# A change to a kernel

A Trainium2 kernel in Tile for eight cores. Each change is traced through the code before it is run; then its result is given, and at the end why.

## The inputs

From the reference program:

~~~python
D_MODEL = 1024
BATCH = 1
SEQ = 2048
DEPTH = 2
HEAD_DIM = 64
MIX_WIDTH = D_MODEL
A_HEADS = MIX_WIDTH // 2 // HEAD_DIM
A_PATTERNS = ((128, 1), (512, 4), (2048, 16))
B_HEADS = MIX_WIDTH // 2 // (2 * HEAD_DIM)
C_HEADS = MIX_WIDTH // HEAD_DIM
C_KV_HEADS = C_HEADS // 4
C_HALF_WINDOW = 128
Q_BLOCK = 128
A_WIDTH = A_HEADS * HEAD_DIM
B_QK_WIDTH = B_HEADS * 2 * HEAD_DIM
B_V_WIDTH = B_HEADS * 2 * HEAD_DIM
EVEN_IN = 3 * A_WIDTH + 2 * B_QK_WIDTH + B_V_WIDTH + MIX_WIDTH
C_KV_WIDTH = C_KV_HEADS * HEAD_DIM
ODD_IN = MIX_WIDTH + 2 * C_KV_WIDTH + MIX_WIDTH
EPS = 1e-6
NEG_INF = -1e30
kernel_name = "hybrid_dilated_diff_swa_encoder"
_drawn_inputs = setup_float32
def setup_float32(seed: int = 0) -> dict:
    key = jax.random.key(0)
    ks = jax.random.split(key, 16)
    n_even = (DEPTH + 1) // 2
    n_odd = DEPTH // 2
    def nrm(k, shape, scale):
        return jax.random.normal(k, shape, jnp.float32) * scale
    return {
        "x": nrm(ks[0], (BATCH, SEQ, D_MODEL), 1.0),
        "c": nrm(ks[1], (BATCH, D_MODEL), 1.0),
        "ada_w": nrm(ks[2], (DEPTH, D_MODEL, 3 * D_MODEL), 0.5 * D_MODEL ** -0.5),
        "ada_b": nrm(ks[3], (DEPTH, 3 * D_MODEL), 0.02),
        "norm_g": 1.0 + nrm(ks[4], (DEPTH, D_MODEL), 0.05),
        "ab_w_in": nrm(ks[5], (n_even, D_MODEL, EVEN_IN), D_MODEL ** -0.5),
        "ab_w_out": nrm(ks[6], (n_even, MIX_WIDTH, D_MODEL), MIX_WIDTH ** -0.5),
        "diff_lq1": nrm(ks[7], (n_even, HEAD_DIM), 0.1),
        "diff_lk1": nrm(ks[8], (n_even, HEAD_DIM), 0.1),
        "diff_lq2": nrm(ks[9], (n_even, HEAD_DIM), 0.1),
        "diff_lk2": nrm(ks[10], (n_even, HEAD_DIM), 0.1),
        "diff_subln_g": 1.0 + nrm(ks[11], (n_even, 2 * HEAD_DIM), 0.05),
        "c_w_in": nrm(ks[12], (n_odd, D_MODEL, ODD_IN), D_MODEL ** -0.5),
        "c_w_out": nrm(ks[13], (n_odd, MIX_WIDTH, D_MODEL), MIX_WIDTH ** -0.5),
        "c_sink": nrm(ks[14], (n_odd, C_HEADS), 1.0),
        "final_g": 1.0 + nrm(ks[15], (D_MODEL,), 0.05),
    }
def setup_float32(seed=0):
    import zlib
    import numpy as np
    out = dict(_drawn_inputs(seed))
    spreads = {}
    factors = {'ada_b': 4.138,
     'norm_g': 5.104,
     'diff_lq1': 64.0,
     'diff_lk1': 64.0,
     'diff_lq2': 8.0,
     'diff_lk2': 8.0,
     'diff_subln_g': 8.0,
     'c_sink': 7.19}
    for name, (base, spread) in spreads.items():
        noise = np.random.default_rng([zlib.crc32(name.encode()), seed]).standard_normal(out[name].shape)
        drawn = base * np.exp(spread * noise) if base else spread * noise
        out[name] = __import__('jax').numpy.asarray(drawn.astype(out[name].dtype))
    for name, factor in factors.items():
        out[name] = (out[name] * factor).astype(out[name].dtype)
    return out
def setup_inputs():
    return {k: jnp.asarray(v).astype(jnp.bfloat16) for k, v in setup_float32(0).items()}
~~~

## The kernel

This version passes the check below. Parts that the changes do not touch are left out, as marked.

~~~python
import numpy as np
import concourse.bass as bass
from concourse import mybir
from concourse.kernels.custom_comms.mesh import (
    tile_mesh_allgather_device,
    tile_mesh_alltoall_device,
)
GROUPS = [list(range(8))]
F32 = mybir.dt.float32
F16 = mybir.dt.float16
BF16 = mybir.dt.bfloat16
I32 = mybir.dt.int32
# ... lines 13 to 16 left out
BIG = 1e30
def input_shard_spec():
    core = ("core_a", "core_b", "hbm")
    return {"ada_w": (None, None, core), "ada_b": (None, core)}
def core_table():
    t = np.zeros((8, 128, 8), np.float32)
    for p in range(8):
        sa = 2.0 ** -(p + 1)
        sb = 2.0 ** (-2.0 * (p // 2 + 1))
# ... lines 26 to 32 stand in the diff
C_SLOPES = [float(2.0 ** (-(h + 1) / 2.0)) for h in range(16)]
def c_table():
    t = np.zeros((128, 8), np.float32)
    for c in range(8):
        gp, r = c // 4, c % 4
        t[:64, c] = 0.125 / C_SLOPES[8 * gp + r]
        t[64:, c] = 0.125 / C_SLOPES[8 * gp + 4 + r]
    return t
def dist_b_table():
# ... lines 42 to 47 stand in the diff
    cols = []
    at = 0
    def add(key, n, base, half, mult, lo=0, hi=None):
        nonlocal at
        j = np.arange(n)[None, :]
        d = np.abs(p + base - j).astype(np.float32)
        d = np.where(d <= half, d * mult, BIG).astype(np.float32)
        d[:, :lo] = BIG
        if hi is not None:
            d[:, hi:] = BIG
# ... lines 58 to 60 left out
    for pi, mult in ((0, 1), (1, 4)):
        add((pi, "m"), 256, 64, 64, mult)
        add((pi, "f"), 256, 64, 64, mult, lo=64)
        add((pi, "l"), 256, 64, 64, mult, hi=192)
    add((2, "m"), 128, 0, 64, 16)
    add(("C", 0), 384, 128, 128, 1)
    add(("C", 1), 384, 128, 128, 1)
    return np.concatenate(cols, axis=1)
def kernel(tc, ins, outs):
    nc = tc.nc
    out = outs[0]
    pid = nc.partition_id()
    ctab_d = nc.inline_tensor(core_table(), name="core_tab")
    qtab_d = nc.inline_tensor(c_table(), name="q_tab")
# ... lines 75 to 80 stand in the diff
    od = nc.dram_tensor("oa_lin", [2048, 3, 66], F32)
    from contextlib import ExitStack
    es = ExitStack()
    const = es.enter_context(tc.tile_pool(name="const", bufs=1))
# ... lines 85 to 93 stand in the diff
        if flip[0]:
            nc.vector.tensor_copy(out_ap, in_ap)
        else:
            nc.scalar.copy(out_ap, in_ap)
    cT = const.tile([128, 8], BF16, name="cT")
# ... lines 99 to 106 stand in the diff
    nc.scalar.dma_start(idf[:], id_d[:, :])
    qtab = const.tile([128, 8], F32, name="qtab")
    nc.scalar.dma_start(qtab[:], qtab_d[:, :])
    ng = const.tile([128, 2, 8], BF16, name="ng")
    for l in range(2):
        nc.scalar.dma_start(ng[:, l, :], ins["norm_g"][l].rearrange("(k p) -> p k", p=128))
    id16 = const.tile([128, 128], F16, name="id16")
    nc.vector.tensor_copy(id16[:], idf[:])
    idb = const.tile([128, 128], BF16, name="idb")
    nc.vector.tensor_copy(idb[:], idf[:])
    onesf = const.tile([128, 128], F32, name="onesf")
    nc.vector.memset(onesf[:], 1.0)
    mhalf = const.tile([128, 16], F32, name="mhalf")
    nc.gpsimd.memset(mhalf[:], -0.5)
    x_t = [None] * 4
    def load_x(rg, gate_src=None):
        xt4 = work.tile([128, 4, 1024], BF16, name="xt4", tag="Sb")
        if gate_src is not None:
            nc.vector.tensor_copy(xt4[0:1, 0, 0:1], gate_src)
        nc.sync.dma_start(xt4[:], ins["x"][0, rg * 512:(rg + 1) * 512, :].rearrange("(t p) d -> p t d", p=128))
        x_t[rg] = xt4
    load_x(0)
    w0 = ins["ab_w_in"][0].rearrange("(k p) n -> p k n", p=128)
    wr = big.tile([128, 8, 448], BF16, name="wr", tag="wr")
    WR = ((0, (pid * 64, 64)), (64, (pid * 64 + 1536, 64)), (128, (pid * 64 + 512, 64)), (192, (pid * 64 + 2048, 64)), (256, (pid * 64 + 1024, 64)), (320, ((pid // 2) * 128 + 2560, 128)))
    def load_wr(i):
        o, (c0, n) = WR[i]
        nc.sync.dma_start(wr[:, :, o:o + n], w0[:, :, bass.ds(c0, n)])
    for i in range(3):
        load_wr(i)
    cth = const.tile([128, 8], F32, name="cth")
    nc.scalar.activation(cth[:], cT[:], AF.Tanh, scale=0.5)
    nc.vector.tensor_scalar(cth[:], cth[:], 1.0, 0.5, ALU.add, ALU.mult)
    nc.vector.tensor_tensor(cth[:], cth[:], cT[:], ALU.mult)
# ... lines 141 to 175 stand in the diff
        load_wr(i)
    load_x(1, mrow0[0:1, 0:1])
    xT = big.tile([128, 8, 2048], BF16, name="xT", tag="hT")
    ss = const.tile([128, 16], F32, name="ss")
    rstd = const.tile([128, 16], F32, name="rstd")
    rb = big.tile([128, 2048], F32, name="rb", tag="rb")
    def rstd_from(dst, src, n, scale):
        nc.vector.tensor_scalar(dst, src, scale, EPS, ALU.mult, ALU.add)
        nc.gpsimd.tensor_tensor(dst, dst, mhalf[:, 0:n], ALU.pow)
    def x_stage(rg):
# ... lines 186 to 192 stand in the diff
                nc.vector.tensor_tensor_reduce(junk[:], xt4[:, jx, :], xt4[:, jx, :], 1.0, 0.0, ALU.mult, ALU.add, ss[:, t:t + 1])
        rstd_from(rstd[:, rg * 4:rg * 4 + 4], ss[:, rg * 4:rg * 4 + 4], 4, 1.0 / 1024)
        dgf = work.tile([128, 4, 128], F32, name="dgf", tag="SbA")
        nc.gpsimd.tensor_tensor(dgf[:], idf[:].unsqueeze(1).to_broadcast([128, 4, 128]), rstd[:, rg * 4:rg * 4 + 4].unsqueeze(2).to_broadcast([128, 4, 128]), ALU.mult)
        for c2 in range(4):
            tp = psT.tile([128, 1024], BF16, name="T")
            for cc in range(2):
                for jx in range(4):
                    c = c2 * 2 + cc
                    nc.tensor.transpose(tp[:, cc * 512 + jx * 128:cc * 512 + (jx + 1) * 128], xt4[:, jx, c * 128:(c + 1) * 128], idb[:])
            evac(xT[:, c2 * 2:c2 * 2 + 2, rg * 512:(rg + 1) * 512], tp[:].rearrange("p (a b) -> p a b", a=2))
        rp = psO.tile([128, 512], F32, name="o")
        nc.tensor.matmul(rp[:], lhsT=onesf[:], rhs=dgf[:].rearrange("p a b -> p (a b)"), start=True, stop=True)
        evac(rb[:, rg * 512:(rg + 1) * 512], rp[:])
    x_stage(0)
    load_x(2)
    mod_use(0, mall0)
    wm = big.tile([128, 8, 448], F16, name="wm", tag="wm")
    for k in range(8):
        if k % 2 == 0:
            nc.vector.tensor_scalar(wm[:, k, :], wr[:, k, :], modA[:, 0, k:k + 1], None, ALU.mult)
# ... lines 214 to 222 stand in the diff
        for k in range(8):
            nc.tensor.matmul(bp[:, 2 * m:2 * m + 2], lhsT=wr[:, k, m * 128:(m + 1) * 128], rhs=Bhl[:, k, :], start=(k == 0), stop=(k == 7))
    bqk = const.tile([128, 2], F32, name="bqk")
    bps = const.tile([128, 4], F32, name="bps")
    nc.vector.tensor_copy(bps[:], bp[:, 0:4])
    nc.vector.tensor_tensor(bqk[:], bps[:].rearrange("p (a b) -> p a b", b=2)[:, :, 0], bps[:].rearrange("p (a b) -> p a b", b=2)[:, :, 1], ALU.add)
    nc.vector.tensor_scalar(bqk[:, 0:1], bqk[:, 0:1], ctab[:, 2:3], None, ALU.mult)
    bvp = psO.tile([128, 512], F32, name="o")
    for k in range(8):
        for e in range(2):
            nc.tensor.matmul(bvp[:, 0:192], lhsT=Bbc[:, k * 2 + e, :], rhs=wr[:, k, 256:448], start=(k == 0 and e == 0), stop=(k == 7 and e == 1))
    bv = const.tile([128, 192], F32, name="bv")
    nc.vector.tensor_copy(bv[:], bvp[:, 0:192])
    qT = big.tile([128, 2048], F16, name="qT", tag="t7")
# ... lines 237 to 243 stand in the diff
        for m in range(2):
            for k in range(8):
                nc.tensor.matmul(pq[:, m * 512:(m + 1) * 512], lhsT=wm[:, k, m * 128:(m + 1) * 128], rhs=xT[:, k, rs], start=(k == 0), stop=(k == 7))
        qk = work.tile([128, 1024], F32, name="qk", tag="SbA")
        for m in range(2):
            nc.vector.tensor_tensor(qk[:, m * 512:(m + 1) * 512], pq[:, m * 512:(m + 1) * 512], rb[:, rs], ALU.mult)
        nc.scalar.activation(qT[:, rs], qk[:, 0:512], AF.Identity, bias=bqk[:, 0:1], scale=ctab[:, 2:3])
        nc.scalar.activation(kT[:, 256 + rg * 512:256 + (rg + 1) * 512], qk[:, 512:1024], AF.Identity, bias=bqk[:, 1:2])
        for j2 in range(2):
            pv = psO.tile([128, 512], F32, name="o")
            for jj in range(2):
                t = rg * 4 + j2 * 2 + jj
                for k in range(8):
# ... lines 257 to 278 stand in the diff
        return bands[:, at:at + n]
    dA = {k: bandap(k) for k in BAND_COLS if k[0] != "C"}
    dC = [bandap(("C", j)) for j in range(2)]
# ... lines 282 to 295 stand in the diff
    nc.sync.dma_start(vdA[0:256, :].rearrange("(p a) d -> p (a d)", p=128), zt[:])
    nc.sync.dma_start(vdA[2304:2560, :].rearrange("(p a) d -> p (a d)", p=128), zt[:])
    nc.sync.dma_start(vdA[256:2304, :].rearrange("(t p) d -> p t d", p=128), vsb[:, :, 0:64])
    vas = big.tile([128, 53, 64], F16, name="vas", tag="wr")
    va1 = vas[:, 0:17, :]
# ... lines 301 to 304 left out
        nc.sync.dma_start(va2[:, r, :, :], vdA[0:2560, :].rearrange("(t p r) d -> p r t d", p=128, r=4)[:, r, :, :])
    nc.sync.dma_start(va3, vdA[256:2304, :].rearrange("(p r) d -> p r d", r=16))
    wg0 = wpool.tile([128, 8, 1024], BF16, name="wg0", tag="wg0")
    nc.gpsimd.tensor_copy(wg0[0:1, 0, 0:1], qT[0:1, 512:513])
    nc.sync.dma_start(wg0[:], w0[:, :, 3072:4096])
# ... lines 310 to 318 stand in the diff
    wg1 = wqg1[:, :, 1024:2048]
    for c in range(8):
        gp, r = c // 4, c % 4
        for e in range(2):
# ... lines 323 to 326 left out
    nc.sync.dma_start(fg[:], ins["final_g"][:].rearrange("(o n) -> o n", o=1).to_broadcast([128, 1024]))
    sink = const.tile([128, 16], BF16, name="sink")
    nc.sync.dma_start(sink[:], ins["c_sink"][0:1, :].to_broadcast([128, 16]))
# ... lines 330 to 332 left out
    nc.sync.dma_start(subg[:], ins["diff_subln_g"][0, :].rearrange("(p o) -> p o", o=1))
    ysc = const.tile([128, 2], F32, name="ysc")
    nc.vector.memset(ysc[:, 0:1], 0.5)
    nc.vector.tensor_scalar(ysc[:, 1:2], subg[:], 0.5 * 0.8, None, ALU.mult)
    lqk = const.tile([128, 4, 64], BF16, name="lqk")
    for i, nme in enumerate(("diff_lq1", "diff_lk1", "diff_lq2", "diff_lk2")):
        nc.sync.dma_start(lqk[:, i, :], ins[nme][0:1, :].to_broadcast([128, 64]))
    lam = const.tile([128, 4], F32, name="lam")
    ljunk = const.tile([128, 64], F32, name="ljunk")
    for i in range(2):
        nc.vector.tensor_tensor_reduce(ljunk[:], lqk[:, 2 * i, :], lqk[:, 2 * i + 1, :], 1.0, 0.0, ALU.mult, ALU.add, lam[:, i:i + 1])
    nc.scalar.activation(lam[:, 0:2], lam[:, 0:2], AF.Exp)
    nc.vector.tensor_tensor(lam[:, 2:3], lam[:, 1:2], lam[:, 0:1], ALU.subtract)
    nc.vector.tensor_scalar(lam[:, 3:4], lam[:, 2:3], -0.2, None, ALU.add)
    oA = [big.tile([128, 16, 66], F32, name=f"oA{p}", tag=("rb", "t4", "t3")[p]) for p in range(3)]
    def attn_a_group(pi, grp):
        n = 256 if pi < 2 else 128
        Sp = psS.tile([128, 1024], F32, name="S")
        Sb = work.tile([128, 4, 256], F32, name="SbA")
        P = work.tile([128, 4, 256], F16, name="PA")
        nm = work.tile([128, 4], F32, name="nmA")
        for u in range(4):
            t = grp * 4 + u
            if pi == 0:
                q = qT[0:64, t * 128:(t + 1) * 128]
                k = kT[0:64, 256 + t * 128 - 64:256 + t * 128 + 192]
                key = "f" if t == 0 else ("l" if t == 15 else "m")
            elif pi == 1:
                r, b = t // 4, t % 4
                q = qT[0:64, :].rearrange("p (i r) -> p r i", r=4)[:, r, b * 128:(b + 1) * 128]
                k = kT[0:64, :].rearrange("p (i r) -> p r i", r=4)[:, r, b * 128:b * 128 + 256]
                key = "f" if b == 0 else ("l" if b == 3 else "m")
            else:
                q = qT[0:64, :].rearrange("p (i r) -> p r i", r=16)[:, t, :]
                k = kT[0:64, 256:2304].rearrange("p (i r) -> p r i", r=16)[:, t, :]
                key = "m"
            nc.tensor.matmul(Sp[:, u * 256:u * 256 + n], lhsT=q, rhs=k, start=True, stop=True)
            nc.vector.tensor_tensor_reduce(Sb[:, u, 0:n], Sp[:, u * 256:u * 256 + n], dA[pi, key], ctab[:, 0:1], -BIG * 10, ALU.subtract, ALU.max, oA[pi][:, t, 65:66])
        nc.vector.tensor_scalar(nm[:], oA[pi][:, grp * 4:grp * 4 + 4, 65], -1.0, None, ALU.mult)
        for u in range(4):
            t = grp * 4 + u
            nc.scalar.activation(P[:, u, 0:n], Sb[:, u, 0:n], AF.Exp, bias=nm[:, u:u + 1], accum_out=oA[pi][:, t, 64:65])
        nch = n // 128
        PT = work.tile([128, 1024], F16, name="PTA", tag="PT", bufs=3)
        Tp = psT.tile([128, 1024], F16, name="T")
        for u in range(4):
            for ch in range(nch):
# ... lines 380 to 386 stand in the diff
                i = u * nch + ch
                if pi == 0:
                    v = va1[:, t + ch, :]
                elif pi == 1:
                    v = va2[:, t // 4, t % 4 + ch, :]
                else:
                    v = va3[:, t, :]
# ... lines 394 to 431 stand in the diff
        nc.sync.dma_start(odA[:, 1, :].rearrange("(b i r) d -> i r b d", i=128, r=4)[:, r, :, :], oA[1][:, r * 4:(r + 1) * 4, :])
    nc.sync.dma_start(odA[:, 2, :].rearrange("(i r) d -> i r d", r=16), oA[2][:])
# ... lines 434 to 441 stand in the diff
    wts = const.tile([128, 3, 16], F32, name="wts")
    for p in range(3):
        nc.vector.tensor_tensor(wts[:, p, :], om[:, :, p, 65], M[:], ALU.subtract)
    nc.scalar.activation(wts[:], wts[:], AF.Exp)
    den = const.tile([128, 2, 16], F32, name="den")
    nc.vector.tensor_tensor(den[:, 0, :], wts[:, 0, :], om[:, :, 0, 64], ALU.mult)
    for p in (1, 2):
        nc.vector.tensor_tensor(den[:, 1, :], wts[:, p, :], om[:, :, p, 64], ALU.mult)
        nc.vector.tensor_tensor(den[:, 0, :], den[:, 0, :], den[:, 1, :], ALU.add)
    nc.vector.reciprocal(den[:, 1, :], den[:, 0, :])
    sendA = big.tile([128, 8, 2, 64], F16, name="sendA", tag="t3")
    for p in range(3):
        nc.vector.tensor_tensor(wts[:, p, :], wts[:, p, :], den[:, 1, :], ALU.mult)
        nc.gpsimd.tensor_tensor(om[:, :, p, 0:64], om[:, :, p, 0:64], wts[:, p, :].unsqueeze(2).to_broadcast([128, 16, 64]), ALU.mult)
    nc.gpsimd.tensor_tensor(om[:, :, 0, 0:64], om[:, :, 0, 0:64], om[:, :, 1, 0:64], ALU.add)
# ... lines 457 to 464 stand in the diff
        sg = big.tile([128, 8, 256], F16, name=name, tag=tag)
        for c2 in range(4):
            gp = psO.tile([128, 512], F32, name="o")
            for cc in range(2):
                c = c2 * 2 + cc
                for k in range(8):
                    nc.tensor.matmul(gp[:, cc * 256:(cc + 1) * 256], lhsT=wg[:, k, c * 128:(c + 1) * 128], rhs=hsrc[:, k, :], start=(k == 0), stop=(k == 7))
            th = work.tile([128, 512], F32, name="th", tag="PT", bufs=3)
            nc.scalar.activation(th[:], gp[:], AF.Tanh, scale=0.5)
            nc.vector.scalar_tensor_tensor(sg[:, c2 * 2:c2 * 2 + 2, :].rearrange("p a b -> p (a b)"), th[:], 1.0, gp[:], ALU.add, ALU.mult)
        return sg
    def mix_tile(tt, yrows, sg, scales, wo, xres, xnew):
        yT = big.tile([128, 8, 128], F16, name="yT", tag=f"yT{tt}")
        for c4 in range(2):
            Tp = psT.tile([128, 1024], F16, name="T")
            for cc in range(4):
                nc.tensor.transpose(Tp[:, cc * 128:(cc + 1) * 128], yrows(tt, c4 * 4 + cc), id16[:])
            nc.vector.scalar_tensor_tensor(yT[:, c4 * 4:c4 * 4 + 4, :], Tp[:, 0:512].rearrange("p (a b) -> p a b", a=4), scales[c4], sg[:, c4 * 4:c4 * 4 + 4, tt * 128:(tt + 1) * 128], ALU.mult, ALU.mult)
        po = psS.tile([128, 1024], F32, name="S")
        for n in range(2):
            for c in range(8):
                nc.tensor.matmul(po[:, n * 512:(n + 1) * 512], lhsT=yT[:, c, :], rhs=wo[:, c, n * 512:(n + 1) * 512], start=(c == 0), stop=(c == 7))
            ns = slice(n * 512, (n + 1) * 512)
            nc.vector.tensor_tensor(xnew[:, tt, ns], po[:, ns], xres[:, tt, ns], ALU.add)
    def row_rstd(tt, x, ss, r):
        junk1 = work.tile([128, 1024], F16, name="sqj", tag="PA")
        for n in range(2):
            ns = slice(n * 512, (n + 1) * 512)
            nc.scalar.activation(junk1[:, ns], x[:, tt, ns], AF.Square, accum_out=ss[:, tt, n:n + 1])
        nc.vector.tensor_tensor(r[:, tt:tt + 1], ss[:, tt, 0:1], ss[:, tt, 1:2], ALU.add)
        rstd_from(r[:, tt:tt + 1], r[:, tt:tt + 1], 1, 1.0 / 1024)
    wkv1 = big.tile([128, 8, 512], BF16, name="wkv1", tag="rb")
    nc.sync.dma_start(wkv1[:], w1[:, :, 1024:1536])
    xown = big.tile([128, 2, 1024], BF16, name="xown", tag="t6")
    nc.sync.dma_start(xown[:], ins["x"][0, bass.ds(pid * 256, 256), :].rearrange("(t p) d -> p t d", p=128))
    sg0 = gate_proj(wg0, hown, "sg0", "t4")
# ... lines 501 to 511 left out
    nc.vector.tensor_tensor(yB[:].rearrange("p a b d -> p (a b) d"), df[:].rearrange("p a b d -> p (a b) d"), rB[:].rearrange("p a b -> p (a b)").unsqueeze(2).to_broadcast([128, 8, 128]), ALU.mult)
    yA = work.tile([128, 2, 512], F16, name="yA", tag="PA")
# ... lines 514 to 519 left out
    x1 = big.tile([128, 2, 1024], F32, name="x1", tag="om")
# ... lines 521 to 523 left out
    h1T = big.tile([128, 8, 256], F16, name="h1T", tag="t7")
    kvs = big.tile([128, 2, 512], F16, name="kvs", tag="wr")
# ... lines 526 to 528 left out
    q1T = big.tile([128, 8, 256], F16, name="q1T", tag="t4")
    def ln1(tt):
        row_rstd(tt, x1, ss1, r1)
        xn = work.tile([128, 1024], F16, name="xn", tag="SbA")
        nc.vector.tensor_scalar(xn[:], x1[:, tt, :], r1[:, tt:tt + 1], None, ALU.mult)
        tp = psT.tile([128, 1024], F16, name="T")
        for c in range(8):
            nc.tensor.transpose(tp[:, c * 128:(c + 1) * 128], xn[:, c * 128:(c + 1) * 128], id16[:])
# ... lines 537 to 545 stand in the diff
        for m in range(2):
            for k in range(8):
                nc.tensor.matmul(pk[:, m * 128:(m + 1) * 128], lhsT=wkv1[:, k, m * 128:(m + 1) * 128], rhs=h1T[:, k, ts], start=(k == 0), stop=(k == 7))
        for k in range(8):
            nc.tensor.matmul(pk[:, 256:512], lhsT=h1T[:, k, ts], rhs=wkv1[:, k, 256:512], start=(k == 0), stop=(k == 7))
        evac(kvs[:, tt, :], pk[:])
    def q_proj(tt):
        ts = slice(tt * 128, (tt + 1) * 128)
        for c4 in range(2):
            pq = psO.tile([128, 512], F32, name="o")
            for cc in range(4):
                c = c4 * 4 + cc
                for k in range(8):
                    nc.tensor.matmul(pq[:, cc * 128:(cc + 1) * 128], lhsT=wq1[:, k, c * 128:(c + 1) * 128], rhs=h1T[:, k, ts], start=(k == 0), stop=(k == 7))
            nc.vector.tensor_tensor(q1T[:, c4 * 4:c4 * 4 + 4, ts], pq[:].rearrange("p (a b) -> p a b", a=4), qtab[:, c4 * 4:c4 * 4 + 4].unsqueeze(2).to_broadcast([128, 4, 128]), ALU.mult)
    ysc0 = [ysc[:, 0:1], ysc[:, 1:2]]
    mix_tile(0, yrows0, sg0, ysc0, wo0g, xown, x1)
    mix_tile(1, yrows0, sg0, ysc0, wo0g, xown, x1)
    ln1(0)
    nc.sync.dma_start(wo1[:], ins["c_w_out"][0].rearrange("(k p) n -> p k n", p=128))
    wo1g = wo1[:].bitcast(F16)
    for k in range(8):
        nc.gpsimd.tensor_tensor(wo1g[:, k, :], wo1[:, k, :], gate[1][:], ALU.mult)
# ... lines 569 to 572 left out
    tile_mesh_allgather_device(tc, kvall[:, 1:9, :, :].rearrange("p r t f -> p r (t f)"), kvs[:].rearrange("p t f -> p (t f)"), "R p f -> S p R f", replica_groups=GROUPS)
    q_proj(1)
    sg1 = gate_proj(wg1, h1T, "sg1", "wm")
    win = big.tile([128, 4, 512], F16, name="win", tag="t8")
    nc.vector.tensor_copy(win[:], kvall[:].rearrange("p s t f -> p (s t) f")[:, bass.ds(pid * 2 + 1, 4), :])
    yC = big.tile([128, 2, 1024], F16, name="yC", tag="t3")
# ... lines 579 to 581 left out
    def attn_c(tt, half):
        if True:
            op = psO.tile([128, 512], F32, name="o")
            for pr in range(4):
                heads = [half * 8 + pr, half * 8 + 4 + pr]
                c = half * 4 + pr
                Sp = psS.tile([128, 1024], F32, name="S")
                Sb = work.tile([128, 2, 384], F32, name="SbA")
                P = work.tile([128, 2, 384], F16, name="PA")
                for e, h in enumerate(heads):
                    nc.tensor.matmul(Sp[:, e * 512:e * 512 + 384], lhsT=q1T[e * 64:(e + 1) * 64, c, tt * 128:(tt + 1) * 128], rhs=win[e * 64:(e + 1) * 64, tt:tt + 3, half * 128:(half + 1) * 128], start=True, stop=True)
                for e, h in enumerate(heads):
                    nc.vector.tensor_tensor_reduce(Sb[:, e, :], Sp[:, e * 512:e * 512 + 384], dC[tt], C_SLOPES[h], sinkf[:, h:h + 1], ALU.subtract, ALU.max, Mx[:, tt, h:h + 1])
                    nc.vector.tensor_scalar(nMx[:, tt, h:h + 1], Mx[:, tt, h:h + 1], -1.0, None, ALU.mult)
                    nc.scalar.activation(P[:, e, :], Sb[:, e, :], AF.Exp, bias=nMx[:, tt, h:h + 1], accum_out=lC[:, tt, h:h + 1])
                Tp = psT.tile([128, 1024], F16, name="T")
                PT = work.tile([128, 1024], F16, name="PTA", tag="PT", bufs=3)
                for e in range(2):
                    for ch in range(3):
                        i = e * 3 + ch
                        nc.tensor.transpose(Tp[:, i * 128:(i + 1) * 128], P[:, e, ch * 128:(ch + 1) * 128], id16[:])
                evac(PT[:, 0:768], Tp[:, 0:768])
                for e, h in enumerate(heads):
                    g = h // 4
                    for ch in range(3):
                        i = e * 3 + ch
                        nc.tensor.matmul(op[:, (h % 8) * 64:(h % 8) * 64 + 64], lhsT=PT[:, i * 128:(i + 1) * 128], rhs=win[:, tt + ch, 256 + g * 64:256 + (g + 1) * 64], start=(ch == 0), stop=(ch == 2))
            hs = slice(half * 8, half * 8 + 8)
            es_ = work.tile([128, 8], F32, name="esk")
            nc.vector.tensor_tensor(es_[:], sinkf[:, hs], Mx[:, tt, hs], ALU.subtract)
            nc.scalar.activation(es_[:], es_[:], AF.Exp)
            nc.vector.tensor_tensor(es_[:], es_[:], lC[:, tt, hs], ALU.add)
            nc.vector.reciprocal(es_[:], es_[:])
            nc.vector.tensor_tensor(yC[:, tt, half * 512:(half + 1) * 512].rearrange("p (h d) -> p h d", h=8), op[:].rearrange("p (h d) -> p h d", h=8), es_[:].unsqueeze(2).to_broadcast([128, 8, 64]), ALU.mult)
# ... lines 616 to 620 left out
    fin = big.tile([128, 2, 1024], BF16, name="fin", tag="t5")
    def finish_tile(tt):
        mix_tile(tt, yrows1, sg1, ysc1, wo1g, x1, x1)
        row_rstd(tt, x1, ss2, r2)
        for n in range(2):
            ns = slice(n * 512, (n + 1) * 512)
            nc.vector.scalar_tensor_tensor(fin[:, tt, ns], x1[:, tt, ns], r2[:, tt:tt + 1], fg[:, ns], ALU.mult, ALU.mult)
        fall = (big if tt == 0 else wpool).tile([128, 8, 1024], BF16, name="fall", tag="hT" if tt == 0 else "wg0")
        tile_mesh_allgather_device(tc, fall[:], fin[:, tt, :], "R p f -> S p R f", replica_groups=GROUPS)
        dst = out[0, :, :].rearrange("(r t p) d -> t p r d", t=2, p=128)
        for r in range(2):
            nc.sync.dma_start(dst[tt, :, r * 4:r * 4 + 4, :], fall[:, r * 4:r * 4 + 4, :])
    attn_c(0, 0)
    attn_c(0, 1)
    attn_c(1, 0)
# ... lines 636 to 639 stand in the diff
~~~

## The check

Each version is built for the chip and then run in the instruction-level simulator with its race detector on. The run must end, and the outputs must be finite and agree with the reference within bounds. A version can fail by a data race, a semaphore race, a deadlock, NaN or inf, wrong values, a read of memory that it has not written, or a refusal by the build. The simulator fills memory that was never written with NaN and refuses most reads of bytes that still belong to an earlier tile. Tile gives a tile its slot at its first write; tiles of one tag take their slots in the order in which the code first writes them, while other ready work may be reordered; a deadlock over slots is found when the kernel is built.

## Change 1, to the kernel above

~~~diff
--- before.py
+++ after.py
@@ -26,7 +26,7 @@
         t[p, :, 0] = sa
         t[p, :, 1] = sb
         t[p, :64, 2] = 0.125 / sa
-        t[p, 64:, 2] = 0.125 / sb
+        t[p, 64:, 2] = 0.125
         t[p, :, 3] = BIG if p == 0 else 0.0
         t[p, :, 4] = BIG if p == 7 else 0.0
     return t.reshape(8 * 128, 8)
@@ -42,6 +42,19 @@
     p = np.arange(128)[:, None]
     j = np.arange(4096)[None, :]
     return np.abs(2048 + p - j).astype(np.float16)
+def aug_table():
+    pos = np.arange(2048, dtype=np.float32)
+    t = np.zeros((8, 4, 3, 2048), np.float32)
+    for p in range(8):
+        sb = 2.0 ** (-2.0 * (p // 2 + 1))
+        t[p, 2, 0] = pos * sb
+        t[p, 3, 0] = 1.0
+        for v, sgn in ((1, 1.0), (2, -1.0)):
+            t[p, 0, v] = 1.0
+            t[p, 1, v] = 1.0
+            t[p, 2, v] = -sgn
+            t[p, 3, v] = sgn * sb * pos
+    return t.reshape(32, 3 * 2048).astype(np.float16)
 BAND_COLS = {}
 def band_table():
     p = np.arange(128)[:, None]
@@ -75,6 +88,9 @@
     id_d = nc.inline_tensor(np.eye(128, dtype=np.float32), name="id_tab")
     import ml_dtypes
     distb_d = nc.inline_tensor(dist_b_table(), name="distb_tab")
+    aug_d = nc.inline_tensor(aug_table(), name="aug_tab")
+    corr_np = np.maximum(np.arange(128)[:, None] - np.arange(128)[None, :], 0).astype(np.float16)
+    corr_d = nc.inline_tensor(corr_np, name="corr_tab")
     bands_np = band_table().astype(ml_dtypes.bfloat16)
     bands_d = nc.inline_tensor(bands_np, name="bands_tab")
     vd = nc.dram_tensor("va_lin", [2048 + 512, 64], F16)
@@ -85,9 +101,11 @@
     wpool = es.enter_context(tc.tile_pool(name="wpool", bufs=1))
     big = es.enter_context(tc.tile_pool(name="big", bufs=1))
     work = es.enter_context(tc.tile_pool(name="work", bufs=2))
-    psS = es.enter_context(tc.tile_pool(name="psS", bufs=2, space=bass.MemoryType.PSUM))
-    psT = es.enter_context(tc.tile_pool(name="psT", bufs=2, space=bass.MemoryType.PSUM))
-    psO = es.enter_context(tc.tile_pool(name="psO", bufs=2, space=bass.MemoryType.PSUM))
+    ps = ExitStack()
+    def psum_pools(nS, nT, nO):
+        mk = lambda name, n: ps.enter_context(tc.tile_pool(name=name, bufs=n, space=bass.MemoryType.PSUM))
+        return mk("psS", nS), mk("psT", nT), mk("psO", nO)
+    psS, psT, psO = psum_pools(2, 2, 2)
     flip = [0]
     def evac(out_ap, in_ap):
         flip[0] ^= 1
@@ -99,8 +117,9 @@
     nc.sync.dma_start(cT[:], ins["c"][0, :].rearrange("(k p) -> p k", p=128))
     ada0 = big.tile([128, 8, 384], BF16, name="ada0", tag="t5")
     nc.sync.dma_start(ada0[:], ins["ada_w"][0].rearrange("(k p) n -> p k n", p=128))
-    adab = work.tile([1, 768], BF16, name="adab", tag="PA")
-    nc.scalar.dma_start(adab[:], ins["ada_b"][:, :].rearrange("(o l) n -> o (l n)", o=1))
+    adab = const.tile([128, 2, 3], BF16, name="adab")
+    for l in range(2):
+        nc.scalar.dma_start(adab[:, l, :], ins["ada_b"][l].rearrange("(j p) -> p j", p=128))
     ctab = const.tile([128, 8], F32, name="ctab")
     nc.sync.dma_start(ctab[:], ctab_d[bass.ds(pid * 128, 128), :])
     idf = const.tile([128, 128], F32, name="idf")
@@ -141,35 +160,29 @@
     cs = const.tile([128, 8, 2], F16, name="cs")
     nc.vector.tensor_copy(cs[:, :, 0], cth[:])
     nc.vector.tensor_tensor(cs[:, :, 1], cth[:], cs[:, :, 0], ALU.subtract)
-    ones2 = const.tile([2, 128], F32, name="ones2")
-    nc.vector.memset(ones2[:], 1.0)
     modA = const.tile([128, 2, 8], F32, name="modA")
-    modB = const.tile([128, 2, 8], F32, name="modB")
     gate = [const.tile([128, 1024], F16, name=f"gate{l}") for l in range(2)]
     def mod_send(l, ada):
-        mrow = work.tile([2, 384], F32, name="mrow", tag="SbA")
+        mrow = const.tile([128, 3], F32, name=f"mrow{l}")
         mps = psO.tile([128, 512], F32, name="o")
-        for k in range(8):
-            nc.tensor.matmul(mps[0:2, 0:384], lhsT=cs[:, k, :], rhs=ada[:, k, :], start=(k == 0), stop=(k == 7))
-        nc.vector.tensor_copy(mrow[:], mps[0:2, 0:384])
-        nc.vector.tensor_tensor(mrow[0:1, :], mrow[0:1, :], adab[:, l * 384:(l + 1) * 384], ALU.add)
-        mall = big.tile([2, 8, 384], F32, name="mall", tag="om")
-        tile_mesh_allgather_device(tc, mall[:], mrow[:], "R p f -> S p R f", replica_groups=GROUPS)
+        for j in range(3):
+            for k in range(8):
+                nc.tensor.matmul(mps[:, 2 * j:2 * j + 2], lhsT=ada[:, k, j * 128:(j + 1) * 128], rhs=cs[:, k, :], start=(k == 0), stop=(k == 7))
+        mv = mps[:, 0:6].rearrange("p (j e) -> p j e", e=2)
+        nc.vector.tensor_tensor(mrow[:], mv[:, :, 0], adab[:, l, :], ALU.add)
+        nc.vector.tensor_tensor(mrow[:], mrow[:], mv[:, :, 1], ALU.add)
+        mall = const.tile([128, 24], F32, name=f"mall{l}")
+        tile_mesh_allgather_device(tc, mall[:].rearrange("p (r j) -> p r j", r=8), mrow[:], "R p f -> S p R f", replica_groups=GROUPS)
         return mrow, mall
     def mod_use(l, mall):
-        flat = mall[:].rearrange("p r f -> p (r f)")
-        mc = psO.tile([128, 512], F32, name="o")
-        for jx in range(16):
-            nc.tensor.matmul(mc[:, jx:jx + 1], lhsT=flat[:, jx * 128:(jx + 1) * 128], rhs=ones2[:, 0:1], start=True, stop=True)
-        nc.vector.tensor_copy(modB[:, l, :], mc[:, 0:8])
-        nc.vector.tensor_scalar(modA[:, l, :], mc[:, 8:16], 1.0, None, ALU.add)
-        nc.vector.tensor_tensor(modA[:, l, :], modA[:, l, :], ng[:, l, :], ALU.mult)
+        nc.vector.scalar_tensor_tensor(modA[:, l, :], mall[:, 8:16], 1.0, ng[:, l, :], ALU.add, ALU.mult)
     def gate_use(l, mall):
-        flat = mall[:].rearrange("p r f -> p (r f)")
         gps = psS.tile([128, 1024], F32, name="S")
         for hh in range(2):
-            nc.tensor.matmul(gps[:, hh * 512:(hh + 1) * 512], lhsT=ones2[:], rhs=flat[:, 2048 + hh * 512:2560 + hh * 512], start=True, stop=True)
-        nc.vector.tensor_copy(gate[l][:], gps[:])
+            dgg = work.tile([128, 4, 128], F32, name="dgg", tag="SbA")
+            nc.gpsimd.tensor_tensor(dgg[:], idf[:].unsqueeze(1).to_broadcast([128, 4, 128]), mall[:, 16 + hh * 4:20 + hh * 4].unsqueeze(2).to_broadcast([128, 4, 128]), ALU.mult)
+            nc.tensor.matmul(gps[:, hh * 512:(hh + 1) * 512], lhsT=onesf[:], rhs=dgg[:].rearrange("p a b -> p (a b)"), start=True, stop=True)
+        nc.scalar.copy(gate[l][:], gps[:])
     mrow0, mall0 = mod_send(0, ada0)
     nc.vector.tensor_copy(wr[0:1, 0, 192:193], mrow0[0:1, 0:1])
     for i in range(3, 6):
@@ -186,7 +199,7 @@
         xt4 = x_t[rg]
         for jx in range(4):
             t = rg * 4 + jx
-            junk = work.tile([128, 1024], BF16, name="junk", tag="PB")
+            junk = work.tile([128, 1024], BF16, name="junk", tag="PA")
             if jx % 2 == 0:
                 nc.scalar.activation(junk[:], xt4[:, jx, :], AF.Square, accum_out=ss[:, t:t + 1])
             else:
@@ -214,9 +227,9 @@
         else:
             nc.scalar.activation(wm[:, k, :], wr[:, k, :], AF.Identity, scale=modA[:, 0, k:k + 1])
     Bhl = const.tile([128, 8, 2], F16, name="Bhl")
-    nc.vector.tensor_copy(Bhl[:, :, 0], modB[:, 0, :])
-    nc.vector.tensor_tensor(Bhl[:, :, 1], modB[:, 0, :], Bhl[:, :, 0], ALU.subtract)
-    Bbc = work.tile([128, 16, 128], F16, name="Bbc", tag="PB")
+    nc.vector.tensor_copy(Bhl[:, :, 0], mall0[:, 0:8])
+    nc.vector.tensor_tensor(Bhl[:, :, 1], mall0[:, 0:8], Bhl[:, :, 0], ALU.subtract)
+    Bbc = work.tile([128, 16, 128], F16, name="Bbc", tag="PB", bufs=1)
     nc.gpsimd.tensor_copy(Bbc[:], Bhl[:].rearrange("p a b -> p (a b)").unsqueeze(2).to_broadcast([128, 16, 128]))
     bp = psO.tile([128, 512], F32, name="o")
     for m in range(2):
@@ -237,7 +250,15 @@
     kT = big.tile([128, 256 + 2048 + 256], F16, name="kT", tag="t5")
     nc.gpsimd.memset(kT[:, 0:256], 0.0)
     nc.gpsimd.memset(kT[:, 2304:2560], 0.0)
-    vsb = big.tile([128, 16, 192], F16, name="vsb", tag="t6")
+    vsb = big.tile([128, 16, 193], F16, name="vsb", tag="t6")
+    nc.gpsimd.memset(vsb[:, :, 192:193], 1.0)
+    qB = const.tile([68, 2048], F16, name="qB")
+    kB = const.tile([68, 2, 2048], F16, name="kB")
+    def b_copy(rg):
+        rs = slice(rg * 512, (rg + 1) * 512)
+        nc.sync.dma_start(qB[0:64, rs], qT[64:128, rs])
+        for v in range(2):
+            nc.sync.dma_start(kB[0:64, v, rs], kT[64:128, 256 + rg * 512:256 + (rg + 1) * 512])
     def proj_stage(rg):
         rs = slice(rg * 512, (rg + 1) * 512)
         pq = psS.tile([128, 1024], F32, name="S")
@@ -257,22 +278,35 @@
                     nc.tensor.matmul(pv[:, jj * 192:(jj + 1) * 192], lhsT=xT[:, k, t * 128:(t + 1) * 128], rhs=wm[:, k, 256:448], start=(k == 0), stop=(k == 7))
             for jj in range(2):
                 t = rg * 4 + j2 * 2 + jj
-                nc.vector.scalar_tensor_tensor(vsb[:, t, :], pv[:, jj * 192:(jj + 1) * 192], rstd[:, t:t + 1], bv[:], ALU.mult, ALU.add)
+                nc.vector.scalar_tensor_tensor(vsb[:, t, 0:192], pv[:, jj * 192:(jj + 1) * 192], rstd[:, t:t + 1], bv[:], ALU.mult, ALU.add)
     proj_stage(0)
     x_stage(1)
     load_x(3)
+    ada1 = big.tile([128, 8, 384], BF16, name="ada1", tag="t8")
+    nc.vector.tensor_copy(ada1[0:1, 0, 0:1], x_t[3][0:1, 0, 0:1])
+    nc.sync.dma_start(ada1[:], ins["ada_w"][1].rearrange("(k p) n -> p k n", p=128))
+    augr = aug_d[bass.ds(pid * 4, 4), :]
+    nc.sync.dma_start(qB[64:68, :], augr[:, 0:2048])
+    nc.sync.dma_start(kB[64:68, :, :], augr[:, 2048:6144].rearrange("a (v n) -> a v n", v=2))
     proj_stage(1)
+    b_copy(0)
     x_stage(2)
+    mrow1, mall1 = mod_send(1, ada1)
     proj_stage(2)
+    b_copy(1)
     x_stage(3)
     proj_stage(3)
-    gate_use(0, mall0)
-    ada1 = big.tile([128, 8, 384], BF16, name="ada1", tag="t8")
-    nc.sync.dma_start(ada1[:], ins["ada_w"][1].rearrange("(k p) n -> p k n", p=128))
-    mrow1, mall1 = mod_send(1, ada1)
+    b_copy(2)
+    b_copy(3)
     distB = const.tile([128, 4096], F16, name="distB")
+    nc.vector.tensor_copy(distB[0:1, 0:1], ada1[0:1, 0, 0:1])
     nc.sync.dma_start(distB[:], distb_d[:, :])
+    nc.vector.tensor_scalar(distB[:], distB[:], ctab[:, 1:2], None, ALU.mult)
+    corr = const.tile([128, 128], F16, name="corr")
+    nc.sync.dma_start(corr[:], corr_d[:, :])
+    nc.vector.tensor_scalar(corr[:], corr[:], ctab[:, 1:2], -2.0, ALU.mult, ALU.mult)
     bands = const.tile([128, bands_np.shape[1]], BF16, name="bands")
+    nc.vector.tensor_copy(bands[0:1, 0:1], ada1[0:1, 0, 0:1])
     nc.sync.dma_start(bands[:], bands_d[:, :])
     def bandap(key):
         at, n = BAND_COLS[key]
@@ -282,14 +316,11 @@
     nc.vector.tensor_scalar(dC[0][:, 0:128], dC[0][:, 0:128], ctab[:, 3:4], None, ALU.add)
     nc.vector.tensor_scalar(dC[1][:, 256:384], dC[1][:, 256:384], ctab[:, 4:5], None, ALU.add)
     hown = big.tile([128, 8, 256], F16, name="hown", tag="wm")
-    hraw = work.tile([128, 8, 256], BF16, name="hraw", tag="PB")
+    hraw = work.tile([128, 8, 256], BF16, name="hraw", tag="PB", bufs=1)
     nc.vector.tensor_copy(hraw[:], xT[:, :, bass.ds(pid * 256, 256)])
     rown = work.tile([128, 256], F32, name="rown", tag="PA")
     nc.vector.tensor_copy(rown[:], rb[:, bass.ds(pid * 256, 256)])
-    hf = work.tile([128, 8, 256], F32, name="hf", tag="Sb")
-    nc.gpsimd.tensor_tensor(hf[:], hraw[:], rown[:].unsqueeze(1).to_broadcast([128, 8, 256]), ALU.mult)
-    nc.gpsimd.tensor_tensor(hf[:], hf[:], modA[:, 0, :].unsqueeze(2).to_broadcast([128, 8, 256]), ALU.mult)
-    nc.gpsimd.tensor_tensor(hown[:], hf[:], modB[:, 0, :].unsqueeze(2).to_broadcast([128, 8, 256]), ALU.add)
+    hfull = big.tile([128, 8, 256], F32, name="hf", tag="om")
     zt = const.tile([128, 128], F16, name="zt")
     nc.gpsimd.memset(zt[:], 0.0)
     vdA = vd[:, :]
@@ -310,9 +341,6 @@
     wo0 = wpool.tile([128, 8, 1024], BF16, name="wo0", tag="wo")
     nc.gpsimd.tensor_copy(wo0[0:1, 0, 0:1], qT[0:1, 512:513])
     nc.sync.dma_start(wo0[:], ins["ab_w_out"][0].rearrange("(k p) n -> p k n", p=128))
-    wo0g = wo0[:].bitcast(F16)
-    for k in range(8):
-        nc.gpsimd.tensor_tensor(wo0g[:, k, :], wo0[:, k, :], gate[0][:], ALU.mult)
     w1 = ins["c_w_in"][0].rearrange("(k p) n -> p k n", p=128)
     wqg1 = big.tile([128, 8, 2048], BF16, name="wqg1", tag="hT")
     wq1 = wqg1[:, :, 0:1024]
@@ -380,7 +408,7 @@
                 i = u * nch + ch
                 nc.tensor.transpose(Tp[:, i * 128:(i + 1) * 128], P[:, u, ch * 128:(ch + 1) * 128], id16[:])
         evac(PT[:, 0:4 * n], Tp[:, 0:4 * n])
-        op = psO.tile([128, 512], F32, name="o")
+        op = psT.tile([128, 512], F32, name="T")
         for u in range(4):
             t = grp * 4 + u
             for ch in range(nch):
@@ -394,38 +422,90 @@
                 nc.tensor.matmul(op[:, u * 64:(u + 1) * 64], lhsT=PT[:, i * 128:(i + 1) * 128], rhs=v, start=(ch == 0), stop=(ch == nch - 1))
         evac(oA[pi][:, grp * 4:grp * 4 + 4, 0:64], op[:, 0:256].rearrange("p (a b) -> p a b", a=4))
     sendB = big.tile([128, 8, 2, 128], F16, name="sendB", tag="t8")
-    def attn_b_tile(t):
-        Sb = work.tile([128, 2048], F32, name="Sb")
-        mx = work.tile([128, 3], F32, name="mxB")
+    mxB = const.tile([128, 16, 2], F32, name="mxB")
+    nmB = const.tile([128, 16], F32, name="nmB")
+    mhl = const.tile([128, 2, 2, 66], F16, name="mhl")
+    nc.gpsimd.memset(mhl[:], 0.0)
+    rlB = const.tile([128, 16], F32, name="rlB")
+    def b_max(t, hf):
+        Sp = psS.tile([128, 1024], F32, name="S")
+        k0 = hf * 1024
+        nc.tensor.matmul(Sp[:, 0:512], lhsT=qT[64:128, t * 128:(t + 1) * 128], rhs=kT[64:128, 256 + k0:256 + k0 + 512], start=True, stop=True)
+        nc.tensor.matmul(Sp[:, 512:1024], lhsT=qB[0:64, t * 128:(t + 1) * 128], rhs=kB[0:64, 0, k0 + 512:k0 + 1024], start=True, stop=True)
+        junk = work.tile([128, 1024], BF16, name="Bj", tag="Bj")
+        d0 = 2048 - t * 128 + k0
+        nc.vector.tensor_tensor_reduce(junk[:], Sp[:], distB[:, d0:d0 + 1024], 1.0, -BIG * 10 if hf == 0 else mxB[:, t, 0:1], ALU.subtract, ALU.max, mxB[:, t, hf:hf + 1])
+    def b_rows(b):
+        mh = mhl[:, b % 2, :, :]
+        ts = slice(2 * b, 2 * b + 2)
+        nc.gpsimd.tensor_scalar(nmB[:, ts], mxB[:, ts, 1], -1.0, None, ALU.mult)
+        nc.gpsimd.tensor_copy(mh[:, :, 64], nmB[:, ts])
+        nc.gpsimd.tensor_tensor(mh[:, :, 65], nmB[:, ts], mh[:, :, 64], ALU.subtract)
+        mt = psT.tile([128, 512], F32, name="T")
+        for e in range(2):
+            nc.tensor.matmul(mt[0:66, e * 128:(e + 1) * 128], lhsT=mh[:, e, :], rhs=id16[:], start=True, stop=True)
+        nc.vector.tensor_copy(qB[64:66, b * 256:(b + 1) * 256], mt[64:66, 0:256])
+    accB = {}
+    def b_main(b, g):
+        if g == 0:
+            accB[b] = psO.tile([128, 512], F32, name="o")
+        acc = accB[b]
+        Sp = psS.tile([128, 1024], F32, name="S")
+        for j in range(4):
+            kt = g * 4 + j
+            ks = slice(kt * 128, (kt + 1) * 128)
+            if kt < 2 * b or kt > 2 * b + 1:
+                nc.tensor.matmul(Sp[:, j * 256:(j + 1) * 256], lhsT=kB[:, 0 if kt < 2 * b else 1, ks], rhs=qB[:, b * 256:(b + 1) * 256], start=True, stop=True)
+                continue
+            for e in range(2):
+                o = Sp[:, j * 256 + e * 128:j * 256 + (e + 1) * 128]
+                t = 2 * b + e
+                qs = qB[:, t * 128:(t + 1) * 128]
+                nc.tensor.matmul(o, lhsT=kB[:, 1 if kt > t else 0, ks], rhs=qs, start=True, stop=(kt != t))
+                if kt == t:
+                    nc.tensor.matmul(o, lhsT=id16[:], rhs=corr[:], start=False, stop=True)
+        P = work.tile([128, 1024], F16, name="PTB", tag="PTB", bufs=3)
+        nc.scalar.activation(P[:], Sp[:], AF.Exp)
+        for j in range(4):
+            kt = g * 4 + j
+            for e in range(2):
+                nc.tensor.matmul(acc[:, e * 129:(e + 1) * 129], lhsT=P[:, j * 256 + e * 128:j * 256 + (e + 1) * 128], rhs=vsb[:, kt, 64:193], start=(kt == 0), stop=(kt == 15))
+        if g == 3:
+            for e in range(2):
+                t = 2 * b + e
+                nc.vector.reciprocal(rlB[:, t:t + 1], acc[:, e * 129 + 128:e * 129 + 129])
+                nc.vector.tensor_scalar(sendB[:, b, e, :], acc[:, e * 129:e * 129 + 128], rlB[:, t:t + 1], None, ALU.mult)
+    gate_use(0, mall0)
+    ps.close()
+    psS, psT, psO = psum_pools(3, 1, 1)
+    agroups = [(pi, grp) for grp in range(4) for pi in range(3)]
+    def next_a():
+        if agroups:
+            attn_a_group(*agroups.pop(0))
+    def b_block(b, a_slots=()):
+        for g in range(4):
+            b_main(b, g)
+            if b < 7:
+                b_max(2 * b + 2 + g // 2, g % 2)
+            if g in a_slots:
+                next_a()
+        if b < 7:
+            b_rows(b + 1)
+    for t in range(2):
         for hf in range(2):
-            Sp = psS.tile([128, 1024], F32, name="S")
-            for c in range(2):
-                k0 = hf * 1024 + c * 512
-                nc.tensor.matmul(Sp[:, c * 512:(c + 1) * 512], lhsT=qT[64:128, t * 128:(t + 1) * 128], rhs=kT[64:128, 256 + k0:256 + k0 + 512], start=True, stop=True)
-            d0 = 2048 - t * 128 + hf * 1024
-            nc.vector.tensor_tensor_reduce(Sb[:, hf * 1024:(hf + 1) * 1024], Sp[:], distB[:, d0:d0 + 1024], ctab[:, 1:2], -BIG * 10 if hf == 0 else mx[:, 0:1], ALU.subtract, ALU.max, mx[:, hf:hf + 1])
-        nc.vector.tensor_scalar(mx[:, 2:3], mx[:, 1:2], -1.0, None, ALU.mult)
-        P = work.tile([128, 2048], F16, name="PB")
-        l = work.tile([128, 2], F32, name="lB")
-        nc.scalar.activation(P[:], Sb[:], AF.Exp, bias=mx[:, 2:3], accum_out=l[:, 0:1])
-        nc.vector.reciprocal(l[:, 1:2], l[:, 0:1])
-        op = psO.tile([128, 512], F32, name="o")
-        for hf in range(2):
-            Tp = psT.tile([128, 1024], F16, name="T")
-            for j in range(8):
-                nc.tensor.transpose(Tp[:, j * 128:(j + 1) * 128], P[:, hf * 1024 + j * 128:hf * 1024 + (j + 1) * 128], id16[:])
-            PT = work.tile([128, 1024], F16, name="PTB", tag="PT", bufs=3)
-            evac(PT[:], Tp[:])
-            for j in range(8):
-                kt = hf * 8 + j
-                nc.tensor.matmul(op[:, 0:128], lhsT=PT[:, j * 128:(j + 1) * 128], rhs=vsb[:, kt, 64:192], start=(kt == 0), stop=(kt == 15))
-        nc.vector.tensor_scalar(sendB[:, t // 2, t % 2, :], op[:, 0:128], l[:, 1:2], None, ALU.mult)
-    for grp in range(4):
-        for pi in range(3):
-            attn_a_group(pi, grp)
-        if grp == 0:
-            mod_use(1, mall1)
-            gate_use(1, mall1)
+            b_max(t, hf)
+    b_rows(0)
+    b_block(0, (0, 2, 3))
+    nc.gpsimd.tensor_tensor(hfull[:], hraw[:], rown[:].unsqueeze(1).to_broadcast([128, 8, 256]), ALU.mult)
+    nc.gpsimd.tensor_tensor(hfull[:], hfull[:], modA[:, 0, :].unsqueeze(2).to_broadcast([128, 8, 256]), ALU.mult)
+    nc.gpsimd.tensor_tensor(hown[:], hfull[:], mall0[:, 0:8].unsqueeze(2).to_broadcast([128, 8, 256]), ALU.add)
+    mod_use(1, mall1)
+    gate_use(1, mall1)
+    for b in range(1, 4):
+        b_block(b, (0, 2, 3))
+    wo0g = wo0[:].bitcast(F16)
+    for k in range(8):
+        nc.gpsimd.tensor_tensor(wo0g[:, k, :], wo0[:, k, :], gate[0][:], ALU.mult)
     odA = od[:, :, :]
     nc.sync.dma_start(odA[:, 0, :].rearrange("(t i) d -> i t d", i=128), oA[0][:])
     for r in range(4):
@@ -434,8 +514,8 @@
     om = big.tile([128, 16, 3, 66], F32, name="om", tag="om")
     for p in range(3):
         nc.sync.dma_start(om[:, :, p, :], odA[:, p, :].rearrange("(t i) d -> i t d", i=128))
-    for t in range(0, 4):
-        attn_b_tile(t)
+    b_block(4)
+    b_block(5)
     M = const.tile([128, 16], F32, name="mergeM")
     nc.vector.tensor_tensor(M[:], om[:, :, 0, 65], om[:, :, 1, 65], ALU.max)
     nc.vector.tensor_tensor(M[:], M[:], om[:, :, 2, 65], ALU.max)
@@ -457,8 +537,10 @@
     nc.gpsimd.tensor_tensor(sendA[:].rearrange("p s t d -> p (s t) d"), om[:, :, 0, 0:64], om[:, :, 2, 0:64], ALU.add)
     recvA = big.tile([128, 8, 2, 64], F16, name="recvA", tag="wr")
     tile_mesh_alltoall_device(tc, recvA[:].rearrange("p r t d -> p r (t d)"), sendA[:].rearrange("p r t d -> p r (t d)"), replica_groups=GROUPS)
-    for t in range(4, 16):
-        attn_b_tile(t)
+    b_block(6)
+    b_block(7)
+    ps.close()
+    psS, psT, psO = psum_pools(2, 2, 2)
     recvB = big.tile([128, 8, 2, 128], F16, name="recvB", tag="t3")
     tile_mesh_alltoall_device(tc, recvB[:].rearrange("p r t d -> p r (t d)"), sendB[:].rearrange("p r t d -> p r (t d)"), replica_groups=GROUPS)
     def gate_proj(wg, hsrc, name, tag):
@@ -537,9 +619,9 @@
         for c in range(8):
             dst = h1T[:, c, tt * 128:(tt + 1) * 128]
             if c % 2 == 0:
-                nc.vector.tensor_scalar(dst, tp[:, c * 128:(c + 1) * 128], modA[:, 1, c:c + 1], modB[:, 1, c:c + 1], ALU.mult, ALU.add)
+                nc.vector.tensor_scalar(dst, tp[:, c * 128:(c + 1) * 128], modA[:, 1, c:c + 1], mall1[:, c:c + 1], ALU.mult, ALU.add)
             else:
-                nc.scalar.activation(dst, tp[:, c * 128:(c + 1) * 128], AF.Identity, scale=modA[:, 1, c:c + 1], bias=modB[:, 1, c:c + 1])
+                nc.scalar.activation(dst, tp[:, c * 128:(c + 1) * 128], AF.Identity, scale=modA[:, 1, c:c + 1], bias=mall1[:, c:c + 1])
     def kv_proj(tt):
         ts = slice(tt * 128, (tt + 1) * 128)
         pk = psO.tile([128, 512], F32, name="o")
@@ -636,4 +718,5 @@
     finish_tile(0)
     attn_c(1, 1)
     finish_tile(1)
+    ps.close()
     es.close()
~~~

### Trace

1. The diff, hunk by hunk.
- `core_table`: column 2 for partitions 64..127 becomes 0.125.
- `aug_table` and `corr_np`: new DRAM constants, [32, 6144] and [128,128] F16.
- PSUM pools move into their own stack `ps`, reopened as (2,2,2), (3,1,1), (2,2,2).
- `adab`: const [128,2,3]. `mod_send` computes columns; `mall` is const [128,24]; `modB` and `ones2` go. `gate_use` uses diagonal tiles.
- `junk` moves to tag PA; `Bbc` and `hraw` use PB with bufs=1.
- `vsb` widens to 193 with a ones column; `qB` [68,2048] and `kB` [68,2,2048] are new, with `b_copy`.
- `ada1` and `mod_send(1)` are reordered and `corr` is new; distB and corr are scaled.
- `hf` moves to tag om; the `hown` and `wo0g` work moves later.
- `attn_a_group`'s `op` moves to psT.
- `attn_b_tile` becomes `b_max`, `b_rows`, `b_main`, interleaved with A groups.
- `ln1` reads `mall1` as the shift; a final `ps.close()` is added.

2. Scale of the B scores. Before, q carried 0.125/sb and the reduction multiplied (S - dist) by sb. Now q and `bqk[:, 0:1]` carry 0.125, `distB` is multiplied by `ctab[:, 1:2]` = sb, and the reduction uses 1.0. The maximum is the same quantity. sb is a power of two and the distances used reach at most 2047, so the F16 values are exact. This closes.

3. Modulation. For j in 0..2, the eight k matmuls into `mps[:, 2*j:2*j+2]` finish before the next j starts, so a later start cannot cut an open group. The two columns (high and low parts of silu(c)) are summed and `adab` added. Each rank sends three 128-columns, so global chunk r*3+j is column r*3+j of `mall`: 0..7 shift, 8..15 scale, 16..23 gate. `mod_use` forms (scale+1)*ng, as before. `gate_use` broadcasts each diagonal through `onesf`. Every name is written before it is read; this closes.

4. Augmented rows. `qB[64:68]` receives (0, 0, sb*pos, 1) and `kB[64:68, v]` receives (1, 1, -sgn, sgn*sb*pos). The product adds the two row-64/65 values plus sgn*sb*(k-q). v=0 has sgn=+1, giving -dist for keys before the query; v=1 serves keys after it. For kt == t, v=0 is used and `corr` adds -2*sb*max(key-query, 0), with key on the partition as in the transposed score tile. The sign is right.

5. `b_rows`. `mh` is zero except columns 64 and 65, which hold the high and low halves of -max. `lhsT=mh[:, e, :]` with the identity puts them on PSUM partitions 64 and 65, and the VectorE copy goes to `qB[64:66]`, the same partitions. GpSimd touches only SBUF tiles here. Could the aug DMA overwrite these rows afterwards? It is earlier in code on the same bytes, so Tile orders the write after it. Closed. The `b_copy` pieces cover all four 512-column ranges of both `kB` variants before `b_max(0, 0)`.

6. PSUM pools. In the middle phase psS takes 3 x 2 banks, psT 1 and psO 1: eight in all. `accB[b]` holds the only psO slot for block b. Does an A group then need psO? Its `op` is now `psT.tile([128, 512], F32, name="T")`, and its `Tp` has been evacuated by then. `gate_use(1, ...)` takes psS. The next `accB` waits only on the g == 3 reads of the previous block. No cycle appears.

7. Row tiles in `b_max`. The first matmul uses partitions 64..127 and the second 0..63, writing columns 0:512 and 512:1024, which are separate banks. The PSUM page's warning concerns different row tiles in one bank, so this is clear of it.

8. Score groups in `b_main`. For b=0, g=0, kt=0: e=0 issues start, then the `corr` matmul with start=False, and only then e=1 starts in the same bank. The e=0 group is finished when its bits are cleared. This is sound in the written order.

9. Output groups in `b_main`. `acc` is [128,512] F32, exactly one bank, with e=0 in columns 0:129 and e=1 in 129:258. The line is `nc.tensor.matmul(acc[:, e * 129:(e + 1) * 129], ..., start=(kt == 0), stop=(kt == 15))`, with e inside the j loop. Does the second start harm the first group? By hand for b=0:
- kt=0, e=0: start=True; bits of the bank cleared, columns 0:129 written and their bits set.
- kt=0, e=1: start=True; the Trainium skill (PSUM) states that `first_mm` clears the bits of the whole 2 KiB bank on every quadrant written. All 128 partitions are written, so the bits of 0:129 become clear.
- kt=1, e=0: start=False with the bits clear, so it overwrites. The kt=0 sum is lost.
- kt=1, e=1: its bits are set, so it adds correctly.
- kt=2..15: both add.
So each even query tile loses keys 0..127 from both numerator and denominator. The same happens for b=1..7. The passing code kept the accumulation loop innermost per region, as in `attn_a_group`, where ch is inside u.

10. Are the results finite? The ones column gives the denominator at `acc[:, e*129+128]`. `P` is F16 and the shift is the true row maximum, which includes keys 0..127. norm_g is about 5.1 and the weights have scale D^-0.5, so q and k have standard deviation near 5, and 0.125*q·k has one near 28. On cores 0 and 1, sb=0.25, and at t=0, row 0 every remaining key is penalised by at least 32 while near keys are not. An exponent below about -17.3 becomes zero in F16. Many rows with their maximum in keys 0..127 therefore have only zeros left over kt=1..15. The denominator is then exactly 0, because kt=1 overwrote the bank rather than adding to old data.

11. `nc.vector.reciprocal(rlB[:, t:t + 1], ...)` of 0 gives inf, and `tensor_scalar(sendB..., rlB...)` multiplies a zero numerator by inf: NaN. It starts at t=0, when block 0 reaches g == 3. Rows whose remaining keys survive are finite but wrong.

12. Remaining places. `vsb` column 192 is set by memset and `proj_stage` writes only 0:192. The late `hown` reads `hraw`, `rown` and `mall0`, all still live. om first holds `hf` and later the merge tile, in code order. SBUF growth is about 19 KiB gross of const and work tiles, with 4 KiB given back by PB bufs=1. The tags of `kvall` and `wo1` are left out, so no total can be formed; a refusal for space remains possible but is not shown.

13. Weighing. The unfinished e=0 group in `acc` is cut on every schedule that keeps code order on TensorE. It loses values in every even tile, and likely leaves a zero denominator giving inf and NaN in block 0. Rows whose denominator does not vanish would hold wrong values. The forecast is failure by NaN or inf.

Verdict before the run: it produces NaN or inf (chance of passing: 6 in 100).

### Result

The version was refused by the build.

~~~text
ValueError: Not enough space for pool "work" with 49.125 kb per partition, max_allocated=0 in MemoryType.SB. There was 34.21875 kb per partition left
Pool allocated at kernel.py:129
~~~

## Why change 1 failed

Another version passed the same check. Against the failing version:

~~~diff
--- before.py
+++ after.py
@@ -252,8 +252,6 @@
     nc.gpsimd.memset(kT[:, 2304:2560], 0.0)
     vsb = big.tile([128, 16, 193], F16, name="vsb", tag="t6")
     nc.gpsimd.memset(vsb[:, :, 192:193], 1.0)
-    qB = const.tile([68, 2048], F16, name="qB")
-    kB = const.tile([68, 2, 2048], F16, name="kB")
     def b_copy(rg):
         rs = slice(rg * 512, (rg + 1) * 512)
         nc.sync.dma_start(qB[0:64, rs], qT[64:128, rs])
@@ -285,18 +283,19 @@
     ada1 = big.tile([128, 8, 384], BF16, name="ada1", tag="t8")
     nc.vector.tensor_copy(ada1[0:1, 0, 0:1], x_t[3][0:1, 0, 0:1])
     nc.sync.dma_start(ada1[:], ins["ada_w"][1].rearrange("(k p) n -> p k n", p=128))
+    proj_stage(1)
+    x_stage(2)
+    mrow1, mall1 = mod_send(1, ada1)
+    proj_stage(2)
+    x_stage(3)
+    kB = work.tile([68, 2, 2048], F16, name="kB", tag="Sb")
+    qB = work.tile([68, 2048], F16, name="qB", tag="Sb")
     augr = aug_d[bass.ds(pid * 4, 4), :]
     nc.sync.dma_start(qB[64:68, :], augr[:, 0:2048])
     nc.sync.dma_start(kB[64:68, :, :], augr[:, 2048:6144].rearrange("a (v n) -> a v n", v=2))
-    proj_stage(1)
-    b_copy(0)
-    x_stage(2)
-    mrow1, mall1 = mod_send(1, ada1)
-    proj_stage(2)
-    b_copy(1)
-    x_stage(3)
+    for rg in range(3):
+        b_copy(rg)
     proj_stage(3)
-    b_copy(2)
     b_copy(3)
     distB = const.tile([128, 4096], F16, name="distB")
     nc.vector.tensor_copy(distB[0:1, 0:1], ada1[0:1, 0, 0:1])
@@ -401,7 +400,7 @@
             t = grp * 4 + u
             nc.scalar.activation(P[:, u, 0:n], Sb[:, u, 0:n], AF.Exp, bias=nm[:, u:u + 1], accum_out=oA[pi][:, t, 64:65])
         nch = n // 128
-        PT = work.tile([128, 1024], F16, name="PTA", tag="PT", bufs=3)
+        PT = work.tile([128, 1024], F16, name="PTA", tag="PT", bufs=2)
         Tp = psT.tile([128, 1024], F16, name="T")
         for u in range(4):
             for ch in range(nch):
@@ -432,7 +431,7 @@
         k0 = hf * 1024
         nc.tensor.matmul(Sp[:, 0:512], lhsT=qT[64:128, t * 128:(t + 1) * 128], rhs=kT[64:128, 256 + k0:256 + k0 + 512], start=True, stop=True)
         nc.tensor.matmul(Sp[:, 512:1024], lhsT=qB[0:64, t * 128:(t + 1) * 128], rhs=kB[0:64, 0, k0 + 512:k0 + 1024], start=True, stop=True)
-        junk = work.tile([128, 1024], BF16, name="Bj", tag="Bj")
+        junk = work.tile([128, 1024], BF16, name="Bj", tag="Bj", bufs=1)
         d0 = 2048 - t * 128 + k0
         nc.vector.tensor_tensor_reduce(junk[:], Sp[:], distB[:, d0:d0 + 1024], 1.0, -BIG * 10 if hf == 0 else mxB[:, t, 0:1], ALU.subtract, ALU.max, mxB[:, t, hf:hf + 1])
     def b_rows(b):
@@ -469,7 +468,7 @@
         for j in range(4):
             kt = g * 4 + j
             for e in range(2):
-                nc.tensor.matmul(acc[:, e * 129:(e + 1) * 129], lhsT=P[:, j * 256 + e * 128:j * 256 + (e + 1) * 128], rhs=vsb[:, kt, 64:193], start=(kt == 0), stop=(kt == 15))
+                nc.tensor.matmul(acc[:, e * 129:(e + 1) * 129], lhsT=P[:, j * 256 + e * 128:j * 256 + (e + 1) * 128], rhs=vsb[:, kt, 64:193], start=(kt == 0 and e == 0), stop=(kt == 15 and e == 1))
         if g == 3:
             for e in range(2):
                 t = 2 * b + e
@@ -551,7 +550,7 @@
                 c = c2 * 2 + cc
                 for k in range(8):
                     nc.tensor.matmul(gp[:, cc * 256:(cc + 1) * 256], lhsT=wg[:, k, c * 128:(c + 1) * 128], rhs=hsrc[:, k, :], start=(k == 0), stop=(k == 7))
-            th = work.tile([128, 512], F32, name="th", tag="PT", bufs=3)
+            th = work.tile([128, 512], F32, name="th", tag="PT", bufs=2)
             nc.scalar.activation(th[:], gp[:], AF.Tanh, scale=0.5)
             nc.vector.scalar_tensor_tensor(sg[:, c2 * 2:c2 * 2 + 2, :].rearrange("p a b -> p (a b)"), th[:], 1.0, gp[:], ALU.add, ALU.mult)
         return sg
@@ -677,7 +676,7 @@
                     nc.vector.tensor_scalar(nMx[:, tt, h:h + 1], Mx[:, tt, h:h + 1], -1.0, None, ALU.mult)
                     nc.scalar.activation(P[:, e, :], Sb[:, e, :], AF.Exp, bias=nMx[:, tt, h:h + 1], accum_out=lC[:, tt, h:h + 1])
                 Tp = psT.tile([128, 1024], F16, name="T")
-                PT = work.tile([128, 1024], F16, name="PTA", tag="PT", bufs=3)
+                PT = work.tile([128, 1024], F16, name="PTA", tag="PT", bufs=2)
                 for e in range(2):
                     for ch in range(3):
                         i = e * 3 + ch
~~~

The message decides it: `work` needs 49.125 KiB per partition and 34.21875 is left, a shortfall of 14.90625 KiB (15264 bytes).

The large printed `work` tags give 48 KiB in bytes: Sb 2x8192, SbA 2x4096, PA 2x2048, PB 4096, PT 3x2048, Bj 2x2048, PTB 3x2048. The change added Bj and PTB (10240) and halved PB (-4096). It also put `qB` (4096) and `kB` (8192) in `const`. These have 68 rows, but the allocator reserves the bytes on all 128 partitions. Those items alone add 18 KiB, more than the room the earlier kernel had.

The repair moves `kB` and `qB` into the two Sb slots, which no printed tile uses after `x_stage(3)`, saving 12288. `bufs=2` on all three PT uses saves 2048, and `bufs=1` on Bj another 2048. That is 16384 against 15264, so all three are needed. It cures the shortage.

The changed `start=(kt == 0 and e == 0)` is unrelated to the message. It removes the second fault the trace named, which was not run here.

On a chip. The build refuses this version, so no program exists and nothing reaches a chip.

The trace in hindsight. Step 12 went wrong: "so no total can be formed". A lower bound was enough. Counting each printed tag at its largest tile gives about 100.7 KiB for `big` (hT 32768, om 12672 and so on), 32 KiB for `wpool`, and about 34.3 KiB for the printed `const` tiles. That is roughly 167 KiB; with 48 KiB for `work` it is about 215 KiB. The Trainium skill (SBUF) gives about 208 KiB usable. Unseen tiles could only add.

Step 12's growth was also miscounted: gross growth is about 23 KiB, with PB's 4 KiB and `ones2`'s 512 bytes among what is given back. About 19 KiB is the net figure.

Step 9's reading of `start=(kt == 0)` agrees with the skill's zero-region rule, and the passing version changed that line. Steps 10 and 11, on zero denominators and NaN, are not run. Step 13 ranked them above a build refusal, which comes before any execution.

To carry over. When a change adds resident tiles and new work tags, sum each pool's tags at their largest tile times `bufs`, charging every tile on all 128 partitions; a lower bound from the printed tiles that already exceeds the usable SBUF settles the build.
